# A change to a kernel

A Trainium2 kernel in Tile. Each change is traced through the code before it is run; then its result is given, and at the end why.

## The inputs

From the reference program:

~~~python
D_MODEL = 1024
BATCH = 1
SEQ = 256
DEPTH = 2
MLSTM_HEADS = 4
MLSTM_HEAD_DIM = D_MODEL // MLSTM_HEADS
MLSTM_WIDTH = MLSTM_HEADS * MLSTM_HEAD_DIM
MLSTM_CHUNK = 64
QK_CONV_WIDTH = 4
CONV_WIDTH = D_MODEL
SHORT_CONV_K = 3
D_FF = 3584
N_EXPERTS = 8
TOP_K = 2
N_DENSE = (DEPTH + 1) // 2
N_MOE = DEPTH // 2
ALPHA = (2 * DEPTH) ** 0.25
BETA = (8 * DEPTH) ** -0.25
LN_EPS = 1e-5
SPLIT_SIZES = (2 * MLSTM_WIDTH, MLSTM_WIDTH, MLSTM_WIDTH, MLSTM_HEADS, MLSTM_HEADS,
               CONV_WIDTH, CONV_WIDTH, CONV_WIDTH, D_MODEL, D_MODEL)
PROJ_WIDTH = sum(SPLIT_SIZES)
kernel_name = 'hybrid_mlstm_shortconv_moe_deepnorm'
_drawn_inputs = setup_inputs
def setup_inputs(seed: int = 0) -> dict:
    key = jax.random.key(seed)
    ks = jax.random.split(key, 20)
    f32 = jnp.float32
    nrm = lambda k, shape, scale: jax.random.normal(k, shape, f32) * scale
    D, H, W, Wc = D_MODEL, MLSTM_HEADS, MLSTM_WIDTH, CONV_WIDTH
    b_gates = jnp.concatenate(
        [nrm(ks[5], (DEPTH, H), 0.1),
         jnp.linspace(3.0, 6.0, H, dtype=f32)[None, :] + nrm(ks[6], (DEPTH, H), 0.1)], axis=-1)
    return {
        'x': nrm(ks[0], (BATCH, SEQ, D), 1.0),
        'c': nrm(ks[1], (BATCH, D), 1.0),
        'w_ada': nrm(ks[2], (DEPTH, D, 6 * D), 0.5 * D ** -0.5),
        'b_ada': nrm(ks[3], (DEPTH, 6 * D), 0.02),
        'w_in': nrm(ks[4], (DEPTH, D, PROJ_WIDTH), D ** -0.5),
        'b_gates': b_gates,
        'conv_qk': nrm(ks[7], (DEPTH, QK_CONV_WIDTH, 2 * W), QK_CONV_WIDTH ** -0.5),
        'hn_gain': 1.0 + nrm(ks[8], (DEPTH, W), 0.05),
        'conv_short': nrm(ks[9], (DEPTH, SHORT_CONV_K, Wc), SHORT_CONV_K ** -0.5),
        'w_out': nrm(ks[10], (DEPTH, D, D), BETA * D ** -0.5),
        'ln_g': 1.0 + nrm(ks[11], (DEPTH, 2, D), 0.05),
        'ln_b': nrm(ks[12], (DEPTH, 2, D), 0.02),
        'dense_w13': nrm(ks[13], (N_DENSE, D, 2 * D_FF), D ** -0.5),
        'dense_w2': nrm(ks[14], (N_DENSE, D_FF, D), BETA * D_FF ** -0.5),
        'w_router': nrm(ks[15], (N_MOE, D, N_EXPERTS), D ** -0.5),
        'moe_w13': nrm(ks[16], (N_MOE, N_EXPERTS, D, 2 * D_FF), D ** -0.5),
        'moe_w2': nrm(ks[17], (N_MOE, N_EXPERTS, D_FF, D), BETA * D_FF ** -0.5),
    }
def setup_inputs(seed=0):
    import zlib
    import numpy as np
    out = dict(_drawn_inputs(seed))
    spreads = {}
    factors = {'hn_gain': 3.098}
    for name, (base, spread) in spreads.items():
        noise = np.random.default_rng([zlib.crc32(name.encode()), seed]).standard_normal(out[name].shape)
        drawn = base * np.exp(spread * noise) if base else spread * noise
        out[name] = __import__('jax').numpy.asarray(drawn.astype(out[name].dtype))
    for name, factor in factors.items():
        out[name] = (out[name] * factor).astype(out[name].dtype)
    return out
~~~

## The kernel

This version passes the check below. Parts that the changes do not touch are left out, as marked.

~~~python
from collections import deque
from contextlib import ExitStack
import concourse.bass as bass
import concourse.tile as tile
from concourse import mybir
from concourse._compat import with_exitstack
from concourse.masks import make_identity
F32 = mybir.dt.float32
F32R = mybir.dt.float32r
BF = mybir.dt.bfloat16
I32 = mybir.dt.int32
AF = mybir.ActivationFunctionType
OP = mybir.AluOpType
AX = mybir.AxisListType
IN_ORDER = {mybir.EngineType.DVE, mybir.EngineType.Activation}
D = 1024
S = 256
H = 4
DH = 256
FF = 3584
NE = 8
KC = D // 128
STEPS = FF // 512
ALPHA = 4.0 ** 0.25
EPS = 1e-5
OFF = 1000.0
# ... lines 27 to 32 stand in the diff
C_CB, C_CC, C_CX, C_GA, C_GB = 4104, 5128, 6152, 7176, 8200
SH_A, SC_A, G_A, SH_F, SC_F, G_F = range(6)
@with_exitstack
def trunk(ctx: ExitStack, tc: tile.TileContext, x, c, w_ada, b_ada, w_in, b_gates, conv_qk,
          hn_gain, conv_short, w_out, ln_g, ln_b, dense_w13, dense_w2, w_router, moe_w13,
          moe_w2, out):
    nc = tc.nc
    V, A, T, G = nc.vector, nc.scalar, nc.tensor, nc.gpsimd
    const = ctx.enter_context(tc.tile_pool(name="const", bufs=1))
    wts = ctx.enter_context(tc.tile_pool(name="wts", bufs=1))
    big = ctx.enter_context(tc.tile_pool(name="big", bufs=6))
    half = ctx.enter_context(tc.tile_pool(name="half", bufs=5))
    rows = ctx.enter_context(tc.tile_pool(name="rows", bufs=1))
    small = ctx.enter_context(tc.tile_pool(name="small", bufs=2))
    before_moe = ctx.enter_context(ExitStack())
    dense = before_moe.enter_context(tc.tile_pool(name="dense", bufs=1))
    psum = ctx.enter_context(tc.tile_pool(name="psum", bufs=8, space=bass.MemoryType.PSUM))
    def bank(shape=(128, 512), name="bank"):
        return psum.tile(list(shape), F32, tag="bank", name=name)
    def t8(name, dt=F32):
        return big.tile([128, KC, S], dt, tag="t8", name=name)
    def tok8(name, dt=F32):
        return big.tile([128, 2, D], dt, tag="t8", name=name)
    def h4(name, dt=F32, shape=(128, 4, S)):
        return half.tile(list(shape), dt, tag="h4", name=name)
    def bcast(src, n):
        return bass.AP(tensor=src.tensor, offset=src.offset, ap=[[0, 128], [1, n]])
    def split(hi, lo, src):
        A.copy(hi, src)
        V.tensor_tensor(lo, src, hi.bitcast(F32), op=OP.subtract)
    turns = {}
    def turn(name, n, dt, size):
        if name not in turns:
            turns[name] = [0, [wts.tile([128, size], dt, name=f"{name}{i}") for i in range(n)]]
# ... lines 67 to 74 stand in the diff
        a = raw.shape[1]
        hi = turn("hi", NHI, F32R, 1024).rearrange("p (a b) -> p a b", a=a)
        lo = turn("lo", NHI, F32R, 1024).rearrange("p (a b) -> p a b", a=a)
        A.copy(hi, raw)
        if not later:
            V.tensor_tensor(lo, raw, hi.bitcast(F32), op=OP.subtract)
        return (hi, lo, raw) if later else (hi, lo)
    def halves(raw):
        n = raw.shape[1] // 2
        return [raw[:, i * n:i * n + n] for i in range(2)]
    plan, loaded, made = deque(), deque(), deque()
    def next_half():
        load_ahead(1)
        return convert(loaded.popleft(), True)
    def low(hi, lo, raw):
        V.tensor_tensor(lo, raw, hi.bitcast(F32), op=OP.subtract)
        return hi, lo
    def load_ahead(n):
        while len(loaded) < n and plan:
            loaded.extend(halves(load(plan.popleft())))
    def convert_ahead(n):
        while len(made) < n and (loaded or plan):
            load_ahead(1)
            made.append(convert(loaded.popleft()))
    def state():
        return [list(q) for q in (plan, loaded, made)], {k: t[0] for k, t in turns.items()}
    def restore(st):
        for q, old in zip((plan, loaded, made), st[0]):
            q.clear()
            q.extend(old)
        for k, n in st[1].items():
            turns[k][0] = n
    lead = [0]
    def unit():
        for _ in range(2):
            convert_ahead(1)
            yield made.popleft()
            convert_ahead(lead[0])
    def two_units():
        return [hl for _ in range(2) for hl in unit()]
# ... lines 115 to 118 left out
    def kview(w):
        return w.rearrange("(c p) n -> p c n", p=128)
    ident = const.tile([128, 128], F32, name="ident")
# ... lines 122 to 135 left out
        r = small.tile([128, 512], F32, tag="hf", bufs=2, name="prow")[0:n, 0:128]
        for d, src in srcs:
            nc.scalar.dma_start(r[d], src)
        pt = bank()
# ... lines 140 to 166 left out
    def ada_acc(l, s, hf, accs=None):
        c0 = s * D + hf * 512
        acc = accs or [dense.tile([128, 512], F32, tag=f"acc{i}", bufs=2 - i, name=f"acc{i}") for i in range(2)]
        for jh in range(2):
            raw = load(wada[l][:, jh * 4:jh * 4 + 4, c0:c0 + 512])
# ... lines 172 to 181 left out
    def ada_col(l, s, dst, plus, hf, accs=None):
        acc = ada_acc(l, s, hf, accs)
# ... lines 184 to 192 left out
    def ada_row(l, s, dst, hf):
# ... lines 194 to 196 left out
        acc, = ada_acc(l, s, hf)
# ... lines 198 to 203 left out
    def background(more=True):
        while second:
            second.pop(0)()
        if more and tasks:
            second.append(tasks.pop(0)())
# ... lines 209 to 211 left out
    def col_tasks(l, s, plus):
        dst = small.tile([128, 8], F32, tag="adac", bufs=4, name="adac")
        tasks.extend([lambda hf=hf: ada_col(l, s, dst, plus, hf) for hf in range(2)])
        return dst
    def row_tasks(l, s):
        dst = (rows if s == G_F else dense).tile([128, D], F32, tag="g1", name="g1")
        tasks.extend([lambda hf=hf: ada_row(l, s, dst, hf) for hf in range(2)])
# ... lines 219 to 221 left out
        V.tensor_scalar(t, var, EPS, None, op0=OP.add)
        G.tensor_tensor(dst, t, neghalf, op=OP.pow)
# ... lines 224 to 256 left out
    def residual(z, g, b):
        xA = tok8("xA")
        for tb in range(2):
            tc.keep_in_program_order(G.tensor_tensor(xA[:, tb], z[:, tb], g, op=OP.mult))
            G.tensor_tensor(xA[:, tb], xA[:, tb], b, op=OP.add)
        return xA
# ... lines 263 to 266 left out
        V.tensor_tensor(Gc, g, sc1, op=OP.mult)
        V.tensor_tensor(Bc, b, sc1, op=OP.mult)
        V.tensor_tensor(Bc, Bc, sh, op=OP.add)
        return Gc, Bc
    def affine_tile(n, m):
        return small.tile([128, 512], F32, tag="hf", bufs=2, name="hf").rearrange("p (a b) -> p a b", a=n)[:, :, 0:m]
# ... lines 273 to 278 left out
        pt = bank((128, 4, 128))
        for cc in range(4):
# ... lines 281 to 283 left out
    def h_parts(tb, q, pt, Gc, Bc, hi, lo, on_act):
        t = affine_tile(4, 128)
        for cc in range(4):
            ch = q * 4 + cc
            affine(t[:, cc], pt[:, cc], Gc[:, ch:ch + 1], Bc[:, ch:ch + 1], on_act)
        cs, s = slice(q * 4, q * 4 + 4), slice(tb * 128, tb * 128 + 128)
# ... lines 290 to 322 left out
    def group_half(out_, hi, lo, kh):
        for k2, (whi, wlo) in enumerate(unit()):
            for f in range(4):
                o = out_[f // 2][:, f % 2, :]
                fs = slice(f * 128, f * 128 + 128)
                for kk in range(2):
                    k = kh * 4 + k2 * 2 + kk
                    first = k == 0 and f % 2 == 0
# ... lines 331 to 339 left out
        T.matmul(o, ahi, whi, start=start, stop=False)
        T.matmul(o, alo, whi, start=False, stop=False)
        T.matmul(o, ahi, wlo, start=False, stop=stop)
    def proj_units(y, parts, k0, ahi, alo, start, stop):
        for tb in range(2):
# ... lines 345 to 360 left out
        for src, dst in ((slice(4, 8), slice(0, 4)), (slice(0, 4), slice(32, 36))):
# ... lines 362 to 375 left out
        V.scalar_tensor_tensor(f, f, 0.0, e, op0=OP.min, op1=OP.subtract)
        V.tensor_tensor_scan(bb, ones[0:4, 0:1].to_broadcast([4, S]), f, 0.0, op0=OP.mult, op1=OP.add)
        V.tensor_tensor(r, r, bb, op=OP.subtract)
        V.tensor_tensor_scan(M, r, r, 0.0, op0=OP.max, op1=OP.max)
        V.tensor_tensor(e, bb, M, op=OP.add)
# ... lines 381 to 421 left out
        for tb in range(2):
# ... lines 423 to 446 left out
        pt = bank((128, 2, S))
        for tb in range(2):
# ... lines 449 to 452 left out
    def mixer(ctx, l, z, norms, Gc, Bc, xA, g1):
# ... lines 454 to 527 left out
        for h2 in range(2):
            i0 = 6 * h2
            b = group(hi, lo)
            cc = h4("cc")
# ... lines 532 to 536 left out
            for i in range(2):
                up = upads[0]
# ... lines 539 to 566 left out
            for i in range(2):
# ... lines 568 to 573 left out
                cs = slice(h2 * 4 + i * 2, h2 * 4 + i * 2 + 2)
# ... lines 575 to 588 left out
        gb = ln_rows(l, 0, ALPHA)
        return [Norm(tb, y[tb], xA, g1) for tb in range(2)], gb
    def ffn(norms, gb, Gc, Bc, l, g1):
# ... lines 592 to 605 left out
        def up_tokens():
# ... lines 607 to 624 left out
            def then():
                for q in range(2):
                    pt = bank((128, 2, S))
                    for cc in range(2):
                        for tb in range(2):
                            f0 = (2 * q + cc) * 128
                            T.transpose(pt[:, cc, tb * 128:tb * 128 + 128], s[:, tb, f0:f0 + 128], ident)
                    split(ghi[:, 2 * q:2 * q + 2], glo[:, 2 * q:2 * q + 2], pt)
            second.append(then)
            return ghi, glo
        prev = (0, *up_tokens())
        xA = residual(z, *gb)
        for j in range(1, STEPS):
            b = group(hi, lo)
            background(False)
# ... lines 640 to 644 left out
            for i in range(2):
                ls = slice(2 * i, 2 * i + 2)
                V.tensor_tensor(s[:, ls], b[i], s[:, ls], op=OP.mult)
                split(ghi[:, ls], glo[:, ls], s[:, ls])
            background()
            down(*prev)
            prev = (j, ghi, glo)
        background_all()
        down(*prev)
        gb = ln_rows(l, 1, ALPHA)
        return [Norm(tb, y[tb], xA, g1) for tb in range(2)], gb
    @with_exitstack
    def moe(ctx, norms, gb, Gc, Bc, l, g1):
        order_ = ExitStack()
        order_.enter_context(tc.manual_schedule(engines=IN_ORDER | {mybir.EngineType.Pool}))
        z, hf = tok8("z"), t8("hf")
        def h_out(tb, q, pt, on_act):
            for cc in range(4):
                ch = q * 4 + cc
                affine(hf[:, ch, tb * 128:tb * 128 + 128], pt[:, cc], Gc[:, ch:ch + 1], Bc[:, ch:ch + 1], on_act)
        n0, n1 = norms
        for i in range(2):
            n0.half(i)
        n0.rstd()
        n0.out(z)
        for i in range(2):
            n1.half(i)
        n1.rstd()
        pts = [z_turned(0, z, q) for q in range(2)]
# ... lines 674 to 679 stand in the diff
        small = ctx.enter_context(tc.tile_pool(name="msmall", bufs=2))
        xgs = ctx.enter_context(tc.tile_pool(name="xgs", bufs=1))
        iota8 = const.tile([128, 2, NE], F32, name="iota8")
        G.iota(iota8, pattern=[[0, 2], [1, NE]], base=0, channel_multiplier=0, allow_small_or_imprecise_dtypes=True)
        slots = [const.tile([128, 128], F32, name=f"slots{i}") for i in range(3)]
        for i in range(2):
            G.iota(slots[i], pattern=[[1, 128]], base=128 * i - int(OFF), channel_multiplier=0,
                   allow_small_or_imprecise_dtypes=True)
        G.iota(slots[2].rearrange("p (a b) -> p a b", a=2), pattern=[[0, 2], [1, 64]], base=-int(OFF),
               channel_multiplier=0, allow_small_or_imprecise_dtypes=True)
        before = const.tile([128, 128], BF, name="before")
        V.memset(before, 1.0)
        G.affine_select(before, before, pattern=[[1, 128]], compare_op=OP.is_gt, fill=0.0, base=0,
                        channel_multiplier=-1)
        ones_b = const.tile([128, 128], BF, name="ones_b")
        V.memset(ones_b, 1.0)
        lgT = small.tile([NE, S], F32, tag="lgT", bufs=1, name="lgT")
        def logits(tb):
            pl, ts = bank(), slice(tb * 128, tb * 128 + 128)
            for k in range(KC):
                T.matmul(pl[0:NE, 0:128], wr[:, k], hf[:, k, ts], start=k == 0, stop=k == KC - 1)
# ... lines 701 to 703 left out
        made.append(low(*ws[0]))
        for q in range(2):
            h_out(1, q, pts[q], q == 0)
        A.copy(lgT[:, 0:128], pls[0][0:NE, 0:128])
        pls.append(logits(1))
        made.append(low(*ws[1]))
        A.copy(lgT[:, 128:S], pls[1][0:NE, 0:128])
        pt = bank((128, 2, NE))
        for tb in range(2):
            T.transpose(pt[:, tb], lgT[:, tb * 128:tb * 128 + 128], ident[0:NE, 0:NE])
        def r8(name, n=NE, dt=F32):
            return const.tile([128, 2, n], dt, name=name)
        lg, m, eq, oh, e2 = r8("lg"), [r8("m1", 1), r8("m2", 1)], r8("eq"), [r8("oh1"), r8("oh2")], r8("e2", 1)
        ix, p = r8("ix", 1), [r8("p1", 1), r8("p2", 1)]
        V.tensor_copy(lg, pt)
        for i in range(2):
            V.tensor_reduce(m[i], lg, axis=AX.X, op=OP.max)
            V.tensor_tensor(eq, lg, m[i].to_broadcast([128, 2, NE]), op=OP.is_equal)
            V.scalar_tensor_tensor(eq, eq, -float(NE), iota8, op0=OP.mult, op1=OP.add)
            V.tensor_reduce(ix, eq, axis=AX.X, op=OP.min)
            V.tensor_tensor(oh[i], eq, ix.to_broadcast([128, 2, NE]), op=OP.is_equal)
            if i == 0:
                V.scalar_tensor_tensor(lg, oh[0], -3.0e38, lg, op0=OP.mult, op1=OP.add)
        mask = r8("mask", dt=BF)
        V.tensor_tensor(mask, oh[0], oh[1], op=OP.add)
        pp = bank((128, 3, NE))
        for o, parts in ((2, ((ones_b, 0), (ones_b, 1))), (0, ((before, 0),)), (1, ((ones_b, 0), (before, 1)))):
            for i, (w, tb) in enumerate(parts):
                T.matmul(pp[:, o], w, mask[:, tb], start=i == 0, stop=i == len(parts) - 1)
        pos = r8("pos")
# ... lines 734 to 740 stand in the diff
        cnt = const.tile([128, NE], F32, name="cnt")
        V.tensor_copy(cnt, pp[:, 2])
        def order():
            key = const.tile([128, NR], F32, name="key")
            V.scalar_tensor_tensor(key, cnt[:, 0:NR], float(NE), iota8[:, 0, 0:NR], op0=OP.mult, op1=OP.subtract)
            above = const.tile([128, NR, NR], F32, name="above")
            V.tensor_tensor(above, key[:, None, :].to_broadcast([128, NR, NR]),
                            key[:, :, None].to_broadcast([128, NR, NR]), op=OP.is_gt)
            rank = const.tile([128, NR], F32, name="rank")
            V.tensor_reduce(rank, above, axis=AX.X, op=OP.add)
            sel_r = const.tile([128, NR, NR], F32, name="sel_r")
            V.tensor_tensor(sel_r, rank[:, None, :].to_broadcast([128, NR, NR]),
                            iota8[:, 0, 0:NR][:, :, None].to_broadcast([128, NR, NR]), op=OP.is_equal)
            def ranked(src, dst):
                t = small.tile([128, NR, NR], F32, tag="rk", name="rk")
                V.tensor_tensor(t, sel_r, src[:, None, 0:NR].to_broadcast([128, NR, NR]), op=OP.mult)
                V.tensor_reduce(dst, t, axis=AX.X, op=OP.add)
            eid = const.tile([128, NR], F32, name="eid")
            ranked(iota8[:, 0], eid)
# ... lines 760 to 769 stand in the diff
            V.tensor_scalar(heavy, cs[:, 0:1], 128.0, None, op0=OP.is_gt)
            light = const.tile([128, 1], F32, name="light")
            V.tensor_scalar(light, heavy, -1.0, 1.0, op0=OP.mult, op1=OP.add)
            few = const.tile([128, 2], F32, name="few")
            for i, n in enumerate((5, 3)):
                V.tensor_scalar(few[:, i:i + 1], cs[:, NR - n:NR - n + 1], 64.0, None, op0=OP.is_gt)
            V.scalar_tensor_tensor(few[:, 0:1], few[:, 0:1], heavy, few[:, 1:2], op0=OP.mult, op1=OP.add)
            V.scalar_tensor_tensor(few[:, 0:1], light, 3.0, few[:, 0:1], op0=OP.mult, op1=OP.add)
            V.scalar_tensor_tensor(most, most, 5.0, few[:, 0:1], op0=OP.mult, op1=OP.add)
            V.tensor_copy(ints[:, NR:NE], most)
# ... lines 780 to 790 stand in the diff
            if odd not in sets:
                lo_pool, tag = ((big, "t8"), (xgs, "xg"))[odd]
                sets[odd] = (big.tile([128, 2 * D], F32R, tag="t8", name="x_hi"),
                             lo_pool.tile([128, 2 * D], F32R, tag=tag, name="x_lo"))
            return sets[odd]
        def narrow(pieces):
            return pieces[0][2] is slots[2]
        def places(blocks, dt):
            Dm = small.tile([128, 2, len(blocks), 128], dt, tag="Dm", bufs=1, name="Dm")
            for tb in range(2):
                for i, pieces in enumerate(blocks):
                    w = 64 if narrow(pieces) else 128
# ... lines 803 to 810 stand in the diff
                t = affine_tile(2, 128)
                cs = slice(2 * c2, 2 * c2 + 2)
                for i2 in range(2):
                    ch = 2 * c2 + i2
                    pt = bank((128, 128))
                    for tb in range(2):
                        T.matmul(pt, z[:, tb, ch * 128:ch * 128 + 128], Dm[tb], start=tb == 0, stop=tb == 1)
# ... lines 818 to 831 stand in the diff
                copy = A.copy if ch % 2 == 0 else V.tensor_copy
                for r in runs:
                    for c, d in enumerate(xs):
                        if alike[r.start]:
                            copy(d[:, ch, r].rearrange("p n (o s) -> p n o s", o=2),
                                 pt[:, :, r, c * 64:c * 64 + 64].rearrange("p o n s -> p n o s"))
                        else:
                            copy(d[:, ch, r], pt[:, c, r])
            bits.extend([lambda ch=ch: channel(ch) for ch in range(KC)])
            if not spread:
                bits_left(0)
            out_ = []
            for i, pieces in enumerate(blocks):
                if narrow(pieces):
                    out_ += [(d[:, :, i], None, pc) for d, pc in zip(xs, pieces)]
                else:
                    out_.append((*(d[:, :, i] for d in xs), pieces[0]))
            return out_
        def back(block):
            pc, gc, slot = block
            pt = bank()
            for tb in range(2):
                t = small.tile([128, 128], F32, tag="Gt", name="Gt")
                V.tensor_scalar(t, slot, pc[:, tb], gc[:, tb], op0=OP.is_equal, op1=OP.mult)
                T.transpose(pt[:, tb * 128:tb * 128 + 128], t, ident)
            gs = small.tile([128, 1], F32, tag="gs", bufs=4, name="gs")
            V.tensor_reduce(gs, pt[:, 0:S], axis=AX.X, op=OP.add)
            DT = small.tile([128, S], F32, tag="DT", bufs=3, name="DT")
            V.tensor_scalar(DT, pt[:, 0:S], 0.0, None, op0=OP.is_gt)
            return gs, DT
        def block_passes(o, hi, lo, whi, wlo, start, stop):
            if lo is None:
                T.matmul(o, hi, whi, start=start, stop=False)
# ... lines 865 to 871 stand in the diff
                for i, (hi, lo, bl) in enumerate(xs):
                    src, dst = bank(), s[i]
                    for k2, (whi, wlo) in enumerate(parts):
                        for kk in range(2):
# ... lines 876 to 881 stand in the diff
                        t = small.tile([128, 512], F32, tag="ms", bufs=4, name="mt")[0:64]
                        A.copy(t, src[64:128])
                        V.tensor_tensor(t, src[0:64], t, op=OP.add)
                        for n in range(2):
                            A.activation(dst[n * 64:n * 64 + 64], t, AF.Silu)
                    else:
                        A.activation(dst, src, AF.Silu)
            return s
        def turned(xs, s):
            out_ = []
            for i, (hi, lo, bl) in enumerate(xs):
                n = 64 if lo is None else 128
                pt = bank((128, 4, n))
                for cc in range(4):
                    sc = s[i][:, cc * 128:cc * 128 + 128]
                    if lo is None:
                        T.matmul(pt[:, cc], sc, both, start=True, stop=True)
                    else:
                        T.transpose(pt[:, cc], sc, ident)
                ghi = small.tile([128, 4, 128], F32R, tag="mg_hi", bufs=3, name="mg_hi")
                if lo is None:
                    split(ghi[:, :, 0:64], ghi[:, :, 64:128], pt)
                    out_.append((ghi, None))
                else:
                    glo = small.tile([128, 4, 128], F32R, tag="mg_lo", bufs=2, name="mg_lo")
                    split(ghi, glo, pt)
                    out_.append((ghi, glo))
            return out_
        def down(j, ys, gs_):
            for u in range(2):
                for kk, (whi, wlo) in enumerate(unit()):
                    for y, (ghi, glo) in zip(ys, gs_):
                        cc = 2 * u + kk
                        for hf_ in range(2):
                            hs = slice(hf_ * 512, hf_ * 512 + 512)
                            block_passes(y[hf_], ghi[:, cc], None if glo is None else glo[:, cc], whi[:, 0, hs],
                                         wlo[:, 0, hs], j == 0 and cc == 0, j == STEPS - 1 and cc == 3)
                    if bits:
                        bits.popleft()()
        def combine(y, gs, DT):
            ys = h4("ys", F32, (128, 2, 512))
            for hf_ in range(2):
                V.scalar_tensor_tensor(ys[:, hf_], y[hf_], gs, g1[:, hf_ * 512:hf_ * 512 + 512], op0=OP.mult,
                                       op1=OP.mult)
            def add(tb, hf_):
# ... lines 927 to 940 stand in the diff
            for tb in range(2):
                st = small.tile([128, 2, 6], F32, tag="fst", name="fst")
                r = acc[:, tb].rearrange("p (a b) -> p a b", a=2)
                for hf_ in range(2):
                    stats(st, r, hf_)
                mv, rstd = mean_rstd(st)
                for hf_ in range(2):
                    hs = slice(hf_ * 512, hf_ * 512 + 512)
                    o = acc[:, tb, hs]
                    V.scalar_tensor_tensor(o, o, mv[:, 0:1], g[:, hs], op0=OP.subtract, op1=OP.mult)
                    V.scalar_tensor_tensor(o, o, rstd, b[:, hs], op0=OP.mult, op1=OP.add)
                    nc.sync.dma_start(out[0].rearrange("(t p) d -> p t d", p=128)[:, tb, hs], o)
        def dyn(w, e):
            return w[0][bass.ds(e, 1)].rearrange("o (c p) n -> p (o c) n", p=128)
        last = NE - 1
        class Expert:
            def __init__(self, w, xs):
                self.w, self.xs, self.ys, self.bk = w, xs, [], []
        def finish(ex, j, gs_):
            if j == 0:
                ex.ys.extend([bank(), bank()] for _ in gs_)
            down(j, ex.ys, gs_)
            if j == STEPS - 1:
                for y, b_ in zip(ex.ys, ex.bk):
                    bits_left(4)
                    combine(y, *b_)
# ... lines 967 to 974 stand in the diff
                if j == 1:
                    ex.bk.extend(back(bl) for _, _, bl in ex.xs)
                if (ex, j) in at:
                    at[ex, j]()
            finish(*prev)
            bits_left(0)
        def steps_of(*exs):
            return [(ex, j) for ex in exs for j in range(STEPS)]
        x_last = [gather_z((col(pos, last), col(gate, last), slots[0]), 0)]
        convert_ahead(NHI)
        order_.close()
        V.tensor_tensor(e2, m[1], m[0], op=OP.subtract)
        A.activation(e2, e2, AF.Exp)
        V.tensor_scalar(p[1], e2, 1.0, None, op0=OP.add)
        V.reciprocal(p[0], p[1])
        V.tensor_tensor(p[1], e2, p[0], op=OP.mult)
        for i in range(2):
            V.tensor_tensor(oh[i], oh[i], p[i].to_broadcast([128, 2, NE]), op=OP.mult)
# ... lines 993 to 1019 stand in the diff
        def follow(items, at):
            restore(early)
# ... lines 1022 to 1047 stand in the diff
                q.clear()
# ... lines 1049 to 1054 stand in the diff
                pg = small.tile([128, 3, 2, 1], F32, tag="pg", name="pg")
                for i, src in enumerate((pos, gate0, gate)):
                    t = small.tile([128, 2, NE], F32, tag="one2", name="one2")
                    V.tensor_tensor(t, one, src, op=OP.mult)
# ... lines 1059 to 1065 stand in the diff
                    gs_ = turned(xs, up(j, xs))
                    if j == 0:
                        ys = [[bank(), bank()] for _ in bls]
                    down(j, ys, gs_)
                for y, bl in zip(ys, bls):
# ... lines 1071 to 1081 stand in the diff
            else:
                with tc.If(choice < n + 1) as cond_:
                    ways[n]()
                with cond_.Else():
                    choose(n + 1)
        choose(0)
    def ffn_units(steps, lag=1):
        out_ = []
        for i in range(len(steps) + lag):
            if i < len(steps):
                (w13, _), j = steps[i]
                out_ += cols(w13, j * 512) + cols(w13, FF + j * 512)
            if i >= lag:
                (_, w2), j = steps[i - lag]
                out_ += rows_of(w2, j * 4)
        return out_
    def layer_units(w13, w2):
        return ffn_units([((kview(w13), kview(w2)), j) for j in range(STEPS)])
    def mixer_units(l):
        win = kview(w_in[l])
        out_ = [u for cg in range(2) for u in cols(win, C_V + cg * 512)]
        out_ += [u for gi in range(4) for u in cols(win, C_QK + gi * 512)]
        out_ += [u for h2 in range(2) for c0 in (C_CC, C_CX, C_CB, C_GB, C_O, C_GA) for u in cols(win, c0 + h2 * 512)]
        return out_ + rows_of(kview(w_out[l]), 0, 4)
    def expect_start(kh):
        us = mixer_units(0)
        plan.extend([us[kh], us[2 + kh], us[4 + kh]])
        if kh == 1:
# ... lines 1110 to 1116 stand in the diff
        for s, dst, plus in ((SH_A, sh0, 0.0), (SC_A, sc0, 1.0)):
            a = h4("accs", F32, (128, 2, 512))
            parts.append(ada_col(0, s, dst, plus, hf, [a[:, 0], a[:, 1]]))
        for then in parts:
            then()
    def first_residual(z):
        xA = tok8("xA")
        V.tensor_scalar(xA, z, ALPHA, None, op0=OP.mult)
        return xA
    norms = None
    for l in range(2):
        if l == 0:
            Gc, Bc, res = sc0, sh0, first_residual
        else:
            z = tok8("z")
            Gc, Bc = fold(0, 1, sc1, sh)
            res = lambda z, gb=gb: residual(z, *gb)
# ... lines 1134 to 1137 left out
        norms, gb = mixer(l, z, norms, Gc, Bc, res, g1)
        Gc, Bc = fold(l, 0, sc1, sh)
        if l == 0:
            g1f = row_tasks(l, G_F)
            sh, sc1 = col_tasks(1, SH_A, 0.0), col_tasks(1, SC_A, 1.0)
            norms, gb = ffn(norms, gb, Gc, Bc, l, g1f)
        else:
            moe(norms, gb, Gc, Bc, l, g1f)
_INS = ['x', 'c', 'w_ada', 'b_ada', 'w_in', 'b_gates', 'conv_qk', 'hn_gain', 'conv_short', 'w_out', 'ln_g',
        'ln_b', 'dense_w13', 'dense_w2', 'w_router', 'moe_w13', 'moe_w2']
_OUTS = [((1, 256, 1024), 'float32')]
def kernel(**inputs):
# ... lines 1150 to 1156 left out
    for name in _INS:
        a = _np.ascontiguousarray(inputs[name])
        arrays[f"in_{name}_dram"] = a
        args.append(nc.dram_tensor(f"in_{name}_dram", a.shape, _mybir.dt.from_np(a.dtype), kind="ExternalInput").ap())
    for i, (shape, dtype) in enumerate(_OUTS):
        dt = _mybir.dt.from_np(_np.dtype(dtype))
        args.append(nc.dram_tensor(f"out_{i}_dram", shape, dt, kind="ExternalOutput").ap())
# ... lines 1164 to 1166 left out
    got = tuple(r.results[0][f"out_{i}_dram"] for i in range(len(_OUTS)))
    return got[0]
~~~

## The check

Each version is built for the chip and then run in the instruction-level simulator with its race detector on. The run must end, and the outputs must be finite and agree with the reference within bounds. A version can fail by a data race, a semaphore race, a deadlock, NaN or inf, wrong values, a read of memory that it has not written, or a refusal by the build. The simulator fills memory that was never written with NaN and refuses most reads of bytes that still belong to an earlier tile. Tile gives a tile its slot at its first write; tiles of one tag take their slots in the order in which the code first writes them, while other ready work may be reordered; a deadlock over slots is found when the kernel is built.

## Change 1, to the kernel above

~~~diff
--- before.py
+++ after.py
@@ -27,6 +27,8 @@
 NRAW = 4
 NHI = 7
 AHEAD = 4
+BETW = 5
+SPARE = 2
 LEAD = 1
 NR = NE - 1
 C_QK, C_V, C_O, C_IG, C_FG = 0, 2048, 3072, 4096, 4100
@@ -67,8 +69,8 @@
         t = turns[name]
         t[0] += 1
         return t[1][t[0] % n]
-    def load(src):
-        raw = turn("raw", NRAW, F32, 2048).rearrange("p (a b) -> p a b", a=src.shape[1])
+    def load(src, raw=None):
+        raw = (turn("raw", NRAW, F32, 2048) if raw is None else raw).rearrange("p (a b) -> p a b", a=src.shape[1])
         nc.sync.dma_start(raw, src)
         return raw
     def convert(raw, later=False):
@@ -674,6 +676,9 @@
         for q in range(2):
             h_out(0, q, pts[q], True)
         ws = [next_half() for _ in range(2)]
+        load_ahead(2 * NRAW - 2)
+        for _ in range(SPARE):
+            loaded.extend(halves(load(plan.popleft(), big.tile([128, 2 * D], F32, tag="t8", name="raw"))))
         n1.out(z)
         before_moe.close()
         const = ctx.enter_context(tc.tile_pool(name="mconst", bufs=1))
@@ -734,7 +739,7 @@
         V.scalar_tensor_tensor(pos, mask, -OFF, pp[:, 0:2], op0=OP.mult, op1=OP.add)
         gate = r8("gate")
         pos_r, gate_r = r8("pos_r", NR), r8("gate_r", NR)
-        pos_x, gate_x = r8("pos_x", 1), r8("gate_x", 1)
+        pos_x = r8("pos_x", 1)
         def col(t, e):
             return t[:, :, e:e + 1]
         ints = const.tile([128, NE], I32, name="ints")
@@ -760,10 +765,11 @@
             V.tensor_copy(ints[:, 0:NR], eid)
             cs = const.tile([128, NR], F32, name="cs")
             ranked(cnt, cs)
-            over = const.tile([128, 3], F32, name="over")
+            over = const.tile([128, 4], F32, name="over")
             V.tensor_scalar(over[:, 0:1], cnt[:, NR:NE], 128.0, None, op0=OP.is_gt)
             V.tensor_scalar(over[:, 1:2], cs[:, 0:1], 192.0, None, op0=OP.is_gt)
             V.tensor_scalar(over[:, 2:3], cs[:, 1:2], 128.0, None, op0=OP.is_gt)
+            V.tensor_scalar(over[:, 3:4], cs[:, NR - 1:NR], 64.0, None, op0=OP.is_gt)
             most = const.tile([128, 1], F32, name="most")
             V.tensor_reduce(most, over, axis=AX.X, op=OP.max)
             heavy = const.tile([128, 1], F32, name="heavy")
@@ -780,11 +786,8 @@
             for tb in range(2):
                 ranked(pos[:, tb], pos_r[:, tb])
                 ranked(gate[:, tb], gate_r[:, tb])
-            for dst, src, o0, o6 in ((pos_x, pos_r, -128.0, -64.0), (gate_x, gate_r, 0.0, 0.0)):
-                V.tensor_scalar(dst, col(src, 0), o0, heavy, op0=OP.add, op1=OP.mult)
-                t = small.tile([128, 2, 1], F32, tag="px", name="px")
-                V.tensor_scalar(t, col(src, NR - 1), o6, light, op0=OP.add, op1=OP.mult)
-                V.tensor_tensor(dst, dst, t, op=OP.add)
+            V.tensor_scalar(pos_x, col(pos_r, 0), -128.0, None, op0=OP.add)
+            return sel_r
         bits, sets = deque(), {}
         def xset(odd):
             odd %= 2
@@ -803,8 +806,8 @@
                     for c, (pc, gc, slot) in enumerate(pieces):
                         V.tensor_scalar(Dm[:, tb, i, c * w:c * w + w], slot[:, 0:w], pc[:, tb], None, op0=OP.is_equal)
             return [Dm[:, tb].rearrange("p n s -> p (n s)") for tb in range(2)]
-        def xviews(odd, n):
-            return [t.rearrange("p (k n s) -> p k n s", k=KC, s=128)[:, :, 0:n] for t in xset(odd)]
+        def xviews(odd, n, place=0):
+            return [t.rearrange("p (k n s) -> p k n s", k=KC, s=128)[:, :, place:place + n] for t in xset(odd)]
         def gather_z(block, odd):
             Dm, (hi, lo) = places([[block]], F32), xviews(odd, 1)
             for c2 in range(KC // 2):
@@ -818,14 +821,14 @@
                     affine(t[:, i2], pt, Gc[:, ch:ch + 1], Bc[:, ch:ch + 1], i2 == 0)
                 split(hi[:, cs, 0], lo[:, cs, 0], t)
             return hi[:, :, 0], lo[:, :, 0], block
-        def gather(blocks, odd, spread=True):
+        def gather(blocks, odd, place=0, spread=True):
             n = len(blocks)
-            Dm, xs = places(blocks, F32R), xviews(odd, n)
+            Dm, xs = places(blocks, F32R), xviews(odd, n, place)
             alike = [narrow(pieces) for pieces in blocks]
             runs = [slice(0, n)] if len(set(alike)) == 1 else [slice(i, i + 1) for i in range(n)]
             def channel(ch):
                 pt = bank((128, 2, n, 128))
-                for o, h in enumerate((hhi, hlo)):
+                for o, h in enumerate(h_parts_):
                     for tb in range(2):
                         T.matmul(pt[:, o].rearrange("p n s -> p (n s)"), h[:, tb, ch * 128:ch * 128 + 128], Dm[tb],
                                  start=tb == 0, stop=tb == 1)
@@ -865,7 +868,7 @@
                 T.matmul(o, hi, wlo, start=False, stop=stop)
             else:
                 passes(o, hi, lo, whi, wlo, start, stop)
-        def up(j, xs):
+        def up(j, xs, early_bits=False):
             s = [small.tile([128, 512], F32, tag="ms", bufs=4, name="ms") for _ in xs]
             for c0 in (j * 512, FF + j * 512):
                 parts = two_units() if len(xs) > 1 else (hl for _ in range(2) for hl in unit())
@@ -876,6 +879,8 @@
                             k = k2 * 2 + kk
                             block_passes(src, hi[:, k], None if lo is None else lo[:, k], whi[:, kk], wlo[:, kk],
                                          k == 0, k == KC - 1)
+                    if early_bits and bits:
+                        bits.popleft()()
                     if c0 == FF + j * 512:
                         V.tensor_tensor(dst, src, dst, op=OP.mult)
                     elif lo is None:
@@ -927,14 +932,14 @@
                 if True:
                     po = bank()
                     T.matmul(po, DT[:, tb * 128:tb * 128 + 128], ys[:, hf_], start=True, stop=True)
-                    a = acc[:, tb, hf_ * 512:hf_ * 512 + 512]
+                    a = acc_[0][:, tb, hf_ * 512:hf_ * 512 + 512]
                     V.tensor_tensor(a, po, a, op=OP.add)
             bits.extend([lambda tb=tb, hf_=hf_: add(tb, hf_) for tb in range(2) for hf_ in range(2)])
         def bits_left(n):
             while len(bits) > n:
                 bits.popleft()()
         def last_norm():
-            raw = turn("raw", NRAW, F32, 2048)
+            acc, raw = acc_[0], turn("raw", NRAW, F32, 2048)
             g, b = raw[:, 0:D], raw[:, D:2 * D]
             nc.sync.dma_start(g, bcast(ln_g[l, 1], D))
             nc.sync.dma_start(b, bcast(ln_b[l, 1], D))
@@ -967,8 +972,9 @@
         def run(items, at):
             prev = None
             for ex, j in items:
-                s = up(j, ex.xs)
-                background()
+                if j == 0 and prev:
+                    bits_left(0)
+                s = up(j, ex.xs, prev is None)
                 if prev:
                     finish(*prev)
                 prev = (ex, j, turned(ex.xs, s))
@@ -993,27 +999,38 @@
         V.tensor_tensor(gate, oh[0], oh[1], op=OP.add)
         gate0 = r8("gate0")
         V.tensor_copy(gate0, gate)
-        order()
-        hhi, hlo = tok8("h_hi", F32R), tok8("h_lo", F32R)
-        for tb in range(2):
-            for q in range(2):
-                pt = bank((128, 4, 128))
-                for cc in range(4):
-                    T.transpose(pt[:, cc], hf[:, q * 4 + cc, tb * 128:tb * 128 + 128], ident)
-                ds = slice(q * 512, q * 512 + 512)
-                split(hhi[:, tb, ds], hlo[:, tb, ds], pt.rearrange("p a b -> p (a b)"))
-        acc = residual(z, *gb)
+        sel_r = order()
         regs = [nc.values_load(ints[0:1, r:r + 1], engines=[mybir.EngineType.SP], min_val=0, max_val=last)
                 for r in range(NR)]
         w_r = [(dyn(moe_w13, r), dyn(moe_w2, r)) for r in regs]
         def ranked_block(r):
             return col(pos_r, r), col(gate_r, r), slots[0]
+        h_parts_, acc_, x_first = [], [], []
+        def tokens():
+            h_parts_.extend((tok8("h_hi", F32R), tok8("h_lo", F32R)))
+            for tb in range(2):
+                for q in range(2):
+                    pt = bank((128, 4, 128))
+                    for cc in range(4):
+                        T.transpose(pt[:, cc], hf[:, q * 4 + cc, tb * 128:tb * 128 + 128], ident)
+                    split(*(h[:, tb, q * 512:q * 512 + 512] for h in h_parts_), pt.rearrange("p a b -> p (a b)"))
+            acc_.append(residual(z, *gb))
+            first_and_last()
+        def light_block(r):
+            return col(pos_r, r), col(gate_r, r), slots[2]
         def first_and_last():
-            return gather([[ranked_block(0)], [(pos_x, gate_x, slots[2]), (*ranked_block(NR - 1)[0:2], slots[2])]], 1)
-        x_first = []
-        e_last = Expert(None, x_last)
-        run(steps_of(e_last), {(e_last, 2): lambda: x_first.extend(first_and_last())})
-        plan.extend(ffn_units([(w_r[0], 0), (w_r[NR - 1], 0)])[0:NHI // 2 + NRAW])
+            x0, xx, x6 = gather([[ranked_block(0)], [(pos_x, col(gate_r, 0), slots[2]), light_block(NR - 1)]], 1)
+            e_light.xs.append(x6)
+            x_first.extend((x0, xx))
+        e_last, e_light = Expert(None, x_last), Expert(None, [])
+        items = steps_of(e_light)
+        for j in range(STEPS):
+            items.insert(j + max(0, j - 3), (e_last, j))
+        w_last = kview(moe_w13[0, last]), kview(moe_w2[0, last])
+        us = ffn_units([(w_r[NR - 1] if ex is e_light else w_last, j) for ex, j in items])
+        plan.extend(us[4 * 6 - 2:])
+        run(items, {(e_last, 1): tokens})
+        plan.extend(ffn_units([(w_r[0], 0), (w_r[NR - 2], 0)])[0:NHI // 2 + NRAW])
         convert_ahead(NHI)
         load_ahead(2 * NRAW)
         early = state()
@@ -1022,26 +1039,23 @@
             lead[0] = LEAD
             plan.extend(ffn_units([(ex.w, j) for ex, j in items])[NHI // 2 + NRAW:])
             run(items, at)
-        def ranked(x_0, x_6, narrow):
-            xs = [x_0] + [[] for _ in range(NR - 2)] + [x_6]
-            ex = [Expert(w, x) for w, x in zip(w_r, xs)]
-            items = steps_of(*ex[:0:-1])
+        def ranked(x_0, narrow):
+            ex = [Expert(w, []) for w in w_r]
+            ex[0].xs.extend(x_0)
+            items = steps_of(*ex[NR - 2:0:-1])
             for j in range(STEPS):
-                items.insert(int(j * (narrow / 2 + 2)) + j, (ex[0], j))
-            rs, at, before, groups = list(range(NR - 2, 0, -1)), {}, (ex[-1], 3), 0
+                items.insert(int(j * BETW) + j, (ex[0], j))
+            rs, blocks = list(range(NR - 2, 0, -1)), []
             while rs:
-                blocks, first = [], rs[0]
-                while rs and len(blocks) < 2:
-                    n = 2 if rs[0] > NR - narrow else 1
-                    blocks.append([rs.pop(0) for _ in range(n)])
-                def fetch(blocks=blocks, odd=groups):
-                    got = gather([[(*ranked_block(r)[0:2], slots[2 if r >= NR - narrow else 0]) for r in b]
-                                  for b in blocks], odd)
-                    for r, x in zip((r for b in blocks for r in b), got):
-                        ex[r].xs.append(x)
-                at[before] = fetch
-                before, groups = (ex[(rs or [0])[0] + 1], 2), groups + 1
-            follow(items, at)
+                n = 2 if rs[0] > NR - narrow else 1
+                blocks.append([rs.pop(0) for _ in range(n)])
+            def fetch(bs, place):
+                got = gather([[(light_block if r >= NR - narrow else ranked_block)(r) for r in b] for b in bs], 0, place)
+                for r, x in zip((r for b in bs for r in b), got):
+                    ex[r].xs.append(x)
+            fetch(blocks[0:2], 0)
+            follow(items, {(ex[blocks[i - 1][0]], 2): lambda i=i: fetch(blocks[i:i + 1], i % 2)
+                           for i in range(2, len(blocks))})
             last_norm()
         def general():
             for q in (plan, loaded, made):
@@ -1049,6 +1063,11 @@
             ctr = const.tile([128, 1], F32, name="ctr")
             V.memset(ctr, 0.0)
             V.memset(gate0[:, :, last:NE], 0.0)
+            done = small.tile([128, 2, NR], F32, tag="done", bufs=1, name="done")
+            V.tensor_scalar(done, pos[:, :, 0:NR], 64.0 - OFF, None, op0=OP.is_lt)
+            V.tensor_tensor(done, done, sel_r[:, None, NR - 1].to_broadcast([128, 2, NR]), op=OP.mult)
+            V.tensor_tensor(done, done, gate[:, :, 0:NR], op=OP.mult)
+            V.tensor_tensor(gate0[:, :, 0:NR], gate[:, :, 0:NR], done, op=OP.subtract)
             with tc.For_i(0, NE, 1) as e:
                 one = small.tile([128, 2, NE], F32, tag="one", name="one")
                 V.tensor_scalar(one, iota8, ctr, None, op0=OP.is_equal)
@@ -1059,7 +1078,7 @@
                     V.tensor_reduce(pg[:, i], t, axis=AX.X, op=OP.add)
                 V.tensor_scalar(ctr, ctr, 1.0, None, op0=OP.add)
                 bls = [(pg[:, 0], pg[:, 1 + i], slots[i]) for i in range(2)]
-                xs = gather([[bl] for bl in bls], 0, False)
+                xs = gather([[bl] for bl in bls], 0, spread=False)
                 ys = []
                 plan.extend(ffn_units([((dyn(moe_w13, e), dyn(moe_w2, e)), j) for j in range(STEPS)], 0))
                 for j in range(STEPS):
@@ -1071,11 +1090,9 @@
                     combine(y, *back(bl))
                     bits_left(0)
             last_norm()
-        x0, xx, x6 = x_first
         choice = nc.values_load(ints[0:1, NR:NE], min_val=0, max_val=9)
-        ways = [lambda: ranked([x0, xx], [x6], 5), lambda: ranked([x0, xx], [x6], 3),
-                lambda: ranked([x0, xx], [x6], 1), lambda: ranked([x0], [x6], 3),
-                lambda: ranked([x0], [xx, x6], 1), general]
+        ways = [lambda: ranked(x_first, 5), lambda: ranked(x_first, 3), lambda: ranked(x_first, 1),
+                lambda: ranked(x_first[0:1], 3), lambda: ranked(x_first[0:1], 1), general]
         def choose(n):
             if n == len(ways) - 1:
                 ways[n]()
@@ -1110,7 +1127,7 @@
             plan.extend(us[6:])
             plan.extend(layer_units(dense_w13[0], dense_w2[0]))
             plan.extend(mixer_units(1))
-            plan.extend(layer_units(moe_w13[0, NE - 1], moe_w2[0, NE - 1]))
+            plan.extend(layer_units(moe_w13[0, NE - 1], moe_w2[0, NE - 1])[0:4 * 6 - 2])
     sh0, sc0 = (small.tile([128, 8], F32, tag="adac", bufs=4, name="adac") for _ in range(2))
     def cond_half(hf):
         parts = []
~~~

### Trace

1. The hunks in order.
- Constants `BETW = 5`, `SPARE = 2`.
- `load` takes an optional destination `raw`.
- In `moe`: `load_ahead(2 * NRAW - 2)`, then two loads into new `big` tiles, tag `t8` (bufs 6), `[128, 2 * D]` F32.
- `gate_x` removed.
- `over` widened to 4 columns; the new column is `cs[:, NR - 1:NR] > 64`.
- `pos_x` becomes rank 0's position minus 128; `order` returns `sel_r`.
- `xviews` and `gather` take `place`; `channel` reads `h_parts_`.
- `up` gets `early_bits` and pops from `bits`.
- `add` and `last_norm` read `acc_[0]`.
- `run` drops `background()` and drains `bits` at a new expert's step 0.
- `tokens()` defers `h_hi`, `h_lo` and `xA` (all `t8`) and calls the first gather; `e_light` is interleaved with `e_last`; the plan is split at unit 22.
- `ranked` rebuilt on set 0, places 0 and 1.
- `general` masks `gate0` through `done`; keyword `spread=False`.
- `ways` use `x_first`; `expect_start` plans only 22 units.

2. Does the plan match consumption? `items` starts as seven light steps L0..L6; the inserts go to indices 0, 1, 2, 3, 5, 7, 9. Result: E0 E1 E2 E3 L0 E4 L1 E5 L2 E6 L3 L4 L5 L6. `up` takes four units and `down` two. With `lag=1`, `ffn_units` gives 4 units at i=0 and 6 at each of i=1..3, which is 22 = `4 * 6 - 2`: up E0..E3, down E0..E2. `layer_units(...)[0:22]` gives the same units. `us[22:]` begins with up L0, then down E3, which is the order of `up` then `finish(*prev)` in `run`. The two parts join without a gap.

3. Do the early loads overrun the raw ring? `next_half` twice loads one unit, u1 (u0 is already converted, by `convert_ahead(2)` at the end of `mixer`), and returns both halves with `later=True`; their `low(*ws[i])` reads come further down. `load_ahead(6)` fills `loaded` to six halves: u2, u3, u4, in the other three of `NRAW = 4` buffers. u5 and u6 go to the spare tiles and make no `turn` call. The next ring load happens only when `loaded` is empty. `convert_ahead(NHI)` tops `made` from 4 to 7 out of ten loaded halves and loads nothing. u1's buffer is reloaded only after both `low` calls are traced. Each spare tile is 2048 × 4 = 8192 bytes per partition, equal to `t8`, and its DMA writes it whole.

4. Do the `t8` slots suffice? At the spare loads, `z` and `hf` are written, two spares are added, and the mixer's `xA` is held by `Norm`; `n1.half` and `n1.rstd` are traced before, `n1.out(z)` after. That is five, with mixer tiles whose readers sit in left-out lines and precede this point. Set 0 in `gather_z` takes `x_hi` and `x_lo`, both from `big`: with the mixer's `xA` released, z, hf, two spares, x_hi, x_lo make six. The spares hold units u5, u6 (of up E1), converted at the latest inside `up(1, ...)`. `tokens` runs at `at[e_last, 1]`, after that. There: z, hf, x_hi0, x_lo0, h_hi, h_lo make six. `xA` then needs `hf`'s slot; its last readers are the transposes in `tokens`, traced before `residual`. `x_hi1` needs `z`'s slot; `residual` is its last reader, on GpSimd, and needs nothing from the gather. Set 1's low half comes from `xgs`. No slot waits on a later instruction.

5. Is set 1 written before L0 reads it? `gather` queues eight `channel` bits after E1. Each `down` pops four: down E1 in item E2, down E2 in item E3. At L0, `j == 0 and prev` calls `bits_left(0)` in any case. `early_bits` is true only for E0, when `bits` is empty. `back` reads `pos_r`, written by `order()` before `run`. `acc_` is filled at E1, long before the first `combine` at E6.

6. PSUM, eight banks of tag `bank`. `e_last.ys` holds 2 from finish E0, `e_light.ys` 2 from finish L0, both released by `combine`. Four remain for `src`, `pt`, `po`. `channel` asks `(128, 2, n, 128)`: n=2 is 512 fp32, one bank; n=1 is half. In `ranked`, `ex[0]` with two blocks holds 4. Items: 5.0 placed after 0.0, then inserts at 0, 6, 12, 18, 24, 30, 36 among 35 steps: 0.0, 5.0-5.4, 0.1, 5.5, 5.6, 4.0.., ending 0.6 at index 36, then 1.2..1.6. `finish` of 5.6 runs `combine` during item 4.0, before finish 4.0 allocates. Six are held, two rotate; `up` frees each `src` with its last read there. That fits.

7. The planned prefix in `ranked`. `NHI // 2 + NRAW` = 7 units from steps (rank 0, 0), (rank 5, 0): up, up, of which 7 of 8. Items begin 0.0, 5.0 with `NR - 2` = 5, so `follow`'s slice from 7 continues correctly. Those 14 halves: seven converted, then `load_ahead(8)` with the plan exhausted leaves seven, spanning at most four raw buffers.

8. Are places in set 0 overwritten while still needed? `fetch(blocks[0:2], 0)` writes set 0 after all E steps read it. Blocks: narrow=5 gives [5,4], [3,2], [1]; narrow=3 gives [5,4], [3], [2], [1]; narrow=1 gives five singles. Block i goes to place i % 2 at step 2 of the first expert in block i-1. Narrow=5: block 2 is fetched at 3.2 into place 0, whose users 5 and 4 have ended. Narrow=1: block 2 at 4.2 overwrites rank 5's place, ended; block 4 at 2.2 overwrites rank 3's, ended. Membership: pair [5,4] needs both `r >= NR - narrow`, true for 3 and 5; rank 1 is never light. In `follow`, the first fetch's eight bits must precede up 5.0: `early_bits` pops four, `bits_left(0)` at 5.0 the rest. Expert 0 reads set 1, untouched.

9. The choice. With `light`, the old extra block covered rank 6 above 64; now `over[:, 3:4]` sends that case to `general` through the max over all four columns, each written. Ways 3 and 4 use `x_first[0:1]`, dropping `xx`, whose positions then match no slot. For heavy, `pos_x` against `slots[2]` (base -1000, 64 wide) selects positions 128..191, and `cs[0] > 192` goes to `general`. The gate `col(gate_r, 0)` equals the old heavy `gate_x`.

10. `general`. L processed rank 6's positions 0..63 already. `pos < 64 - OFF` is true only for masked tokens with position below 64, since unmasked ones stay at 0 or above. `sel_r[p, r, e]` is 1 where expert e has rank r, so row `NR - 1` picks rank 6's expert; `[:, None, NR - 1]` gives `[128, 1, NR]`, as the broadcast needs. `gate0` zeroes exactly those tokens; block 1 uses `gate` for positions 128 up. `back` builds `DT` from `> 0`, so zero gates add nothing. How the builder treats `None` followed by an integer index is not printed; the Trainium skill does not say.

11. The removed `background()`: `moe`'s tasks are queued in left-out lines 1134 to 1137; whether any remain at `run` is not printed. `g1` is read in `combine` only, and `h_out` already needs the column tasks finished before `run`.

12. Weighing. No printed line shows a fault. The riskiest new access is the write of `xA` and `x_hi1` into a full six-slot `t8` ring in `tokens`, closed by the order of transposes, `residual(z, *gb)`, `first_and_last()`; next is the reuse of set 0, closed by the key `(ex[blocks[i - 1][0]], 2)`. The forecast is a pass, with a slot deadlock as the residual risk.

Verdict before the run: it passes the check (chance of passing: 70 in 100).

### Result

The version passed the check.

## Why change 1 passed

A near version read memory that it had not written, or went out of bounds:

~~~text
RuntimeError: Attempt to read data for sbuf tensor x_lo_8386 (id: 417) accessed memory that's potentially conflicting with
  - P_6522 (line 419, id: 303)
~~~

From that version to this one:

~~~diff
--- before.py
+++ after.py
@@ -973,7 +973,7 @@
             prev = None
             for ex, j in items:
+                if j == 0 and prev:
+                    bits_left(0)
                 s = up(j, ex.xs, prev is None)
-                if prev is None:
-                    bits_left(0)
                 if prev:
                     finish(*prev)
@@ -1016,4 +1016,5 @@
                     split(*(h[:, tb, q * 512:q * 512 + 512] for h in h_parts_), pt.rearrange("p a b -> p (a b)"))
             acc_.append(residual(z, *gb))
+            first_and_last()
         def light_block(r):
             return col(pos_r, r), col(gate_r, r), slots[2]
@@ -1029,5 +1030,5 @@
         us = ffn_units([(w_r[NR - 1] if ex is e_light else w_last, j) for ex, j in items])
         plan.extend(us[4 * 6 - 2:])
-        run(items, {(e_last, 1): tokens, (e_last, 2): first_and_last})
+        run(items, {(e_last, 1): tokens})
         plan.extend(ffn_units([(w_r[0], 0), (w_r[NR - 2], 0)])[0:NHI // 2 + NRAW])
         convert_ahead(NHI)
~~~

The weak point is set 1: `xset` creates `x_lo` in `xgs` at once, but `gather` only queues eight `channel` lambdas in `bits`, and nothing is written until they are popped. Tile orders a read only after writes that the code traced before it, so every channel must be popped before `up(0, e_light.xs)`. This rule comes from the code and the checker's refusal of bytes that belong to an earlier tile.

The items run E0 E1 E2 E3 L0. Each `down` pops four bits. In the near version `first_and_last` ran at `(e_last, 2)`, and inside the loop of `run` `bits_left(0)` ran only for `prev is None`. One `down` (finish of E2, in item E3) popped channels 0 to 3; `up` at L0 then read `hi[:, k]` for k = 4 to 7 unwritten. For the narrow block `x6`, `gather` hands out a view of set 1's `x_lo` tile as `hi` and `None` as `lo`. That fits the message: a read of `x_lo_8386` conflicting with `P_6522`, an earlier tile whose space had been freed. In `ranked` the near version left four channels of `fetch(blocks[0:2], 0)` (six when rank 0 has one block) until after `up` of step 0.0. That step reads set 1, and `bits_left(0)` drained them before step 5.0, so that spot was safe.

This version calls `first_and_last()` inside `tokens` at `(e_last, 1)`, giving two `down` calls and eight pops, and `if j == 0 and prev: bits_left(0)` drains the queue before the first `up` of any expert but the one that opens the run. Either line alone should close L0 (not run).

On a chip. No chip run of this version is shown, and a pass in the simulator leaves that open.

The trace in hindsight. Step 5 decided it: eight bits queued after E1, four popped in item E2, four in E3, and `bits_left(0)` at L0. That is the fault of the near version, though step 12 listed only the `t8` ring and the reuse of set 0 as risks. The order in step 6 holds: with `BETW = 5` the inserts go to 0, 6, ..., 36, so 30 of the 35 ranked steps (5.0 through 1.1) precede 0.6. Step 8 is false in part in "`early_bits` pops four": `up` pops once for each block and each `c0`, so four in ways 0 to 2 but two in ways 3 and 4, which pass `x_first[0:1]`; `bits_left(0)` at 5.0 drains the rest either way. Steps 4 and 11 rested on left-out lines and step 10 on how the builder treats an index. The pass settles the slot count at the build and `background()` for this run; it settles the `sel_r` index only as far as the build, since it is not shown whether `general` ran.

To carry over. When a change moves the point where a gather queues deferred writes, or interleaves a new consumer, count the pops between the queueing and the first read of the tile, and check for a drain before that read.
